# Token mixer: top-k attention, pooling and gated linear attention, with residual

A Trainium2 kernel in raw Bass, and a series of changes to it. Each change is traced through the code, then its result is given.

The kernel projects normalised tokens with float32r high and low parts of the weights, one `project` group per 128-row tile. A dynamic loop `Fori(0, 2)` with two blocks per trip overlaps four blocks of projections with seven `gla` stages for an even and an odd tile, spread over TensorE, ScalarE and Pool. An unrolled loop over `STEPS` = 48 then takes six heads of eight query tiles through logits in `pA` and `pB`, a masked softmax, transposes in banks 4, 5 and 7, and the product with `v` in bank 6. The mixed rows go through the output projection and a residual add. Engines are ordered by counted semaphores, with `Chain` ordering instructions of one engine among themselves.

## The inputs

The reference program's inputs, by name, type and shape:

~~~text
x: float32 [1, 1024, 1024]
norm_g: float32 [1, 1024]
w_in: float32 [1, 1024, 3540]
att_q_gain: float32 [1, 64]
att_k_gain: float32 [1, 64]
pool_w: float32 [1, 4, 64, 64]
pool_scale: float32 [1, 256]
gla_w_gate: float32 [1, 16, 192]
gla_b_gate: float32 [1, 192]
gla_out_gain: float32 [1, 96]
w_out: float32 [1, 1024, 1024]
~~~

## The kernel

This version passes the check below. Parts that the changes do not touch are left out, as marked.

~~~python
from contextlib import ExitStack
import numpy as np
import concourse.bass as bass
from concourse import mybir
F32 = mybir.dt.float32
F32R = mybir.dt.float32r
BF16 = mybir.dt.bfloat16
U32 = mybir.dt.uint32
I32 = mybir.dt.int32
U8 = mybir.dt.uint8
ALU = mybir.AluOpType
ACT = mybir.ActivationFunctionType
AX = mybir.AxisListType
P = 128
S = 1024
D = 1024
T = S // P
K = D // P
EPS = 1e-6
HEADS, HD = 6, 64
PAIRS = HEADS // 2
IH, IDIM = 4, 64
TOPK = 256
T0 = TOPK // P
TS = T - T0
GH, GK, GV, RANK = 4, 48, 96, 16
GP = 64
TAU = 16.0
CH = 64
WB = 384
NEG = -3.0e38
NEGM = -1.0e30
IDXW = IH * IDIM + IDIM + IH + RANK
C0 = IDXW
CW = 3 * WB
A0 = C0 + CW
AW = 4 * WB
B0 = A0 + AW
BW = 512
WCOLS = B0 + 2 * WB
BLOCK_AT = [0] + [C0 + WB * i for i in range(3)] + [A0 + WB * i for i in range(6)]
BLOCK_W = [IDXW] + [WB] * 8 + [BW - WB]
NBLK = len(BLOCK_W)
NC_UNITS = 3 * T
MOFF = [P * t * (t + 1) // 2 for t in range(T + 1)]
SOFF = [MOFF[t] - MOFF[T0] for t in range(T + 1)]
PADL = 16
CI, CC, CTI, CTS, CON, CCH, CNT, CW1 = 0, 128, 256, 384, 512, 640, 642, 674
CONSTS = 676
class Chain:
    def __init__(self, engine, sem, after_loop_wait=None):
        self.engine, self.sem, self.n, self.off = engine, sem, 0, 0
        self.after_loop_wait = after_loop_wait
    def step(self, ins):
        ins.then_inc(self.sem, 1)
        self.n += 1
    def wait(self):
        self.engine.wait_ge(self.sem, self.off + self.n)
        if self.after_loop_wait and not isinstance(self.off, int):
            self.after_loop_wait(self.engine)
    def link(self, ins):
        self.step(ins)
        self.wait()
    def loop(self, i, stride):
        self.off, self.began, self.stride = i * stride, self.n, stride
    def end(self, rounds):
        assert self.n - self.began == self.stride, (self.n - self.began, self.stride)
        self.off = 0
        self.n += self.stride * (rounds - 1)
def program(nc, d):
    ctx = ExitStack()
    with ctx:
        def sb(name, shape, dt=F32):
            return ctx.enter_context(nc.sbuf_tensor(name, shape, dt))
        def sem(name):
            return ctx.enter_context(nc.semaphore(name))
# ... lines 77 to 92 left out
        neghalf = sb("neghalf", [P, 32])
        qgain = sb("qgain", [P, HD])
        kgain = sb("kgain", [P, HD])
        gain_o = sb("gain_o", [P, GV])
        wg = sb("wg", [RANK + 1, GH * GK])
        pscale = sb("pscale", [P, 2])
        cnt = sb("cnt", [P, TS])
        pat = sb("pat", [P, TS], U32)
        cand = sb("cand", [P, TS], U32)
        inc = sb("inc", [P, TS], U32)
        bit = sb("bit", [P, TS], U32)
        need = sb("need", [P, TS])
        gss = sb("gss", [P, GH])
        grs = sb("grs", [P, GH])
        gdec = sb("gdec", [P, 4])
        dec = sb("dec", [P, 2, 4])
        mx = sb("mx", [P, 3])
        nmx = sb("nmx", [P, 3])
        rsum = sb("rsum", [P, PAIRS, T, 2])
        rinv = sb("rinv", [P, PAIRS, T, 2])
        ssq = sb("ssq", [P, 32])
        rqk = sb("rqk", [P, 32])
        kib = 1024
        placed = {}
        def place(items):
            with ExitStack() as layer:
                at = 0
                for name, shape, dt, first in sorted(items, key=lambda x: x[3]):
                    assert first >= at, (name, first, at)
                    if first > at:
                        layer.enter_context(nc.sbuf_tensor(f"gap_{name}", [P, first - at], U8))
                    placed[name] = layer.enter_context(nc.sbuf_tensor(name, shape, dt))
                    size = int(np.prod(shape[1:])) * {F32: 4, F32R: 4, BF16: 2, U8: 1}[dt]
                    at = first + (size + 31) // 32 * 32
                    placed.setdefault("top", 0)
                    placed["top"] = max(placed["top"], at)
        SC, RL, EV, GL = 124 * kib, 141 * kib, 150 * kib, 156 * kib
        place([("hT_hi", [P, K, S], F32R, 0), ("hT_lo", [P, K, S], F32R, 32 * kib),
# ... lines 131 to 179 left out
        whole = ctx.enter_context(nc.sbuf_tensor("region", [P, v_["top"]], U8))
        del whole
        pA = ctx.enter_context(nc.psum_tensor("pA", [P, 2, 512], F32))
        pB = ctx.enter_context(nc.psum_tensor("pB", [P, 2, 512], F32))
        p4, p5, p6, p7 = (ctx.enter_context(nc.psum_tensor(f"p{i}", [P, 512], F32)) for i in range(4, 8))
        bank = [pA[:, 0, :], pA[:, 1, :], pB[:, 0, :], pB[:, 1, :], p4[:, :], p5[:, :], p6[:, :], p7[:, :]]
        proj_c = nc.dram_tensor("proj_c", [S, CW], F32).ap()
        proj_a = nc.dram_tensor("proj_a", [S, AW], F32).ap()
        pool_d = nc.dram_tensor("pool_d", [2, P, S], F32).ap()
        gla_d = nc.dram_tensor("gla_d", [3, P, P + S], F32).ap()
# ... lines 190 to 232 left out
        SMALL = 8 * 16
        NU = NC_UNITS + 4 * T
        NDOT = TS * IH
        NBK = NU // 4 * 16
        OUT_ORDER = [3, 4, 5, 6, 7, 0, 1, 2]
        OUT_TILES = [0, 1, 2, 3, 6, 4, 5, 7]
        YB_BANK = [1, 3, 6, 7]
        def flat(ap):
            return ap.rearrange("p a n -> p (a n)")
        def tiles(t0, n=1):
            return slice(t0 * P, (t0 + n) * P)
        def idx_kept_after(t):
            return t + 1 if t < T0 else T0 + 2 * (t + 1 - T0)
        def groups(t):
            return [range(a, min(a + 4, t + 1)) for a in range(0, t + 1, 4)]
        STEPS = HEADS * T
        QK_ROUND = 10
        head_group, prob_group, gate_group, plan = {}, {}, {}, []
        group_no = 0
        for i in range(-1, STEPS + 4):
            todo = []
            if i == -1:
                todo += [("head", (0, n)) for n in range(4)]
            elif i // T + 1 < HEADS and 3 <= i % T < 7:
                todo.append(("head", (i // T + 1, i % T - 3)))
            if i > 3 and (i - 3) % (2 * T) == 0:
                todo += [("gate", ((i - 3) // (2 * T) - 1, n)) for n in range(2)]
            if 2 <= i < STEPS + 2:
                todo += [("prob", (i - 2, tuple(grp))) for grp in groups((i - 2) % T)]
            for kind, what in todo:
                {"head": head_group, "prob": prob_group, "gate": gate_group}[kind][what] = group_no + todo.index((kind, what))
            plan.append([(group_no + n, kind, what) for n, (kind, what) in enumerate(todo)])
            group_no += len(todo)
        by_act = [False] * group_no
        for todo in plan:
            for no, kind, what in todo:
                by_act[no] = kind != "gate" and no % 2 == 0
        def wait_kept(engine, no):
            engine.wait_ge(kept_act if by_act[no] else kept_dve, sum(a == by_act[no] for a in by_act[:no + 1]))
        def group_bank(no):
            return bank[(4, 5, 7)[no % 3]]
        def last_prob_group(s):
            return max(no for (step, _), no in prob_group.items() if step == s)
        def alone(engine):
            engine.sem_inc(passed, 1)
        @block.sync
        def _(sp):
            def load_w(n_at, width, k):
                return sp.dma_start(w_raw[:, k, 0:width], d["w"][k * P:(k + 1) * P, n_at:n_at + width])
            sp.dma_start(norm_g[:, :], d["norm_g"]).then_inc(const_in, 16)
            for k in range(K):
# ... lines 284 to 309 left out
            with sp.Fori(0, 2) as it:
                for b in range(2):
                    blk = it * 2 + b
                    for j in range(2):
                        sp.wait_ge(y_done, it * 4 + (2 * b + j) + 1)
                        sp.dma_start(gin[:, j, :], proj_c[bass.ds((blk * 2 + j) * P, P), :]).then_inc(gin_in[j], 16)
                    for t in range(T):
                        sp.wait_ge(proj_kept, it * 16 + (NC_UNITS + 8 * b + t + 1))
                        sp.dma_start(proj_a[tiles(t), bass.ds(blk * WB, WB)], evac[:, t % 4, :]).then_inc(spilled[t % 4], 16)
                        sp.wait_ge(w_ready, it * 16 + (K * (5 + b) + t + 1))
                        sp.dma_start(w_raw[:, t, :], d["w"][t * P:(t + 1) * P, bass.ds(blk * WB + (A0 + 2 * WB), WB)]).then_inc(w_in[t], 16)
                        if t in (0, 7):
                            j = t // 7
                            sp.wait_ge(y_kept, it * 4 + (2 * b + j + 2))
                            alone(sp)
                            sp.dma_start(gla_d[:, :, bass.ds((blk * 2 + j) * P, P)].rearrange("c p n -> p c n"),
# ... lines 326 to 334 left out
            for grp in range(4):
                o = HD * (grp % 2)
                sp.dma_start(wpd[o:o + HD, grp // 2, o:o + HD], d["pool_w"][grp]).then_inc(wpd_in, 16)
            def load_qk(p):
                for w in range(2):
                    sp.dma_start(raw_qk[:, w, :, :], proj_a[:, w * WB + p * P:w * WB + p * P + P].rearrange("(t p) n -> p t n", p=P)).then_inc(qk_in, 16)
# ... lines 341 to 345 left out
            def load_wo(n):
                k, half = n % K, n // K
                if n >= 4:
                    sp.wait_ge(wo_ready, n - 3)
                sp.dma_start(wo_raw[:, n % 4, :], d["w_out"][OUT_ORDER[k] * P:(OUT_ORDER[k] + 1) * P,
                                                            512 * half:512 * half + 512]).then_inc(wo_in[n % 4], 16)
            def swap(h):
                for half in range(2):
                    wait_kept(sp, head_group[h, 1 + 2 * half])
                    cols = slice(512 * half, 512 * half + 512)
                    for a, b in ((0, HD), (HD, 0)):
                        sp.dma_start(kT[a:a + HD, h % 2, 1, cols].bitcast(F32), kT[b:b + HD, h % 2, 0, cols].bitcast(F32)).then_inc(swapped[half], 16)
            swap(0)
            sp.wait_ge(pf_made, 8)
# ... lines 360 to 362 left out
            for u in range(4):
                sp.wait_ge(yb_done, u + 1)
                sp.dma_start(pool_d[u // 2, :, 512 * (u % 2):512 * (u % 2) + 512], zT[:, u // 2, 512 * (u % 2):512 * (u % 2) + 512]).then_inc(yb_out, 16)
            swap(1)
# ... lines 367 to 370 left out
            for h in range(2, HEADS):
                swap(h)
                if h == 2:
                    sp.wait_ge(yb_out, 4 * 16)
                    for n in range(K - PAIRS):
                        sp.dma_start(mix_raw[:, n, :], pool_d[n] if n < 2 else gla_d[n - 2, :, P:]).then_inc(mix_in, 16)
                if h == 3:
                    for n in range(8, 12):
# ... lines 379 to 382 left out
            def out_at(u):
                return (tiles(OUT_TILES[u]), slice(0, 512)) if u < T else (tiles(u - T), slice(512, 1024))
# ... lines 385 to 394 left out
        def _(pe):
            def project(out, t, buf, width, first_k=0, last_k=K, ready=None):
                for k in range(first_k, last_k):
                    if ready is not None:
                        pe.wait_ge(w_ready, ready + k + 1)
                    for n, (a, w) in enumerate(((hT_hi, w_hi), (hT_hi, w_lo), (hT_lo, w_hi))):
                        last = nc.tensor.matmul(out, a[:, k, tiles(t)], w[:, buf, k, 0:width],
                                                start=(k == 0 and n == 0), stop=(k == K - 1 and n == 2))
                return last
# ... lines 404 to 433 left out
            for n in range(1, 4):
                for t in range(T):
# ... lines 436 to 439 left out
                    if u >= 2:
                        pe.wait_ge(proj_kept, u - 1)
                    project(bank[4 + u % 2][:, 0:WB], t, n % 2, WB, ready=n * K if t == 0 else None).then_inc(proj_made, 1)
            pe.wait_ge(dots_relu, NDOT)
            pe.wait_ge(gla_clear, 1)
            def gla(stage_no, i, j, rounds):
                if stage_no == 1:
                    if j == 0:
# ... lines 448 to 450 left out
                if stage_no == 2:
                    pe.wait_ge(ggT_kept, i + 1)
                    nc.tensor.matmul(bank[1][:, 0:GH * GK], ggT[:, :], wg[:, :], start=True, stop=True).then_inc(z_made, 1)
                if stage_no == 3:
                    pe.wait_ge(nl_done, i + 1)
# ... lines 456 to 509 left out
            with pe.Fori(0, 2) as it:
                for b in range(2):
                    for t in range(T):
                        pe.wait_ge(proj_kept, it * 16 + (NC_UNITS + 8 * b + t - 1))
                        project(bank[4 + t % 2][:, 0:WB], t, b, WB, ready=it * 16 + K * (4 + b) if t == 0 else None).then_inc(proj_made, 1)
                        if t == 0:
                            gla(7, it * 4 + (2 * b - 1), 1, None)
# ... lines 517 to 522 left out
            for u in range(8):
# ... lines 524 to 538 left out
                for k in range(K):
                    if u == 0:
                        pe.wait_ge(w_ready, 8 * K + k + 1)
                    for n, (w, a) in enumerate(((w_hi, hT_hi), (w_hi, hT_lo), (w_lo, hT_hi))):
                        last = nc.tensor.matmul(bank[4 + u % 2], w[:, buf, k, col:col + P], a[:, k, 512 * half:512 * half + 512],
                                                start=(k == 0 and n == 0), stop=(k == K - 1 and n == 2))
                last.then_inc(pf_made, 1)
            def turn(no, kind, what):
                if no >= 3:
                    wait_kept(pe, no - 3)
                if kind == "head":
                    (h, n), w = what, what[1] % 2
                    sources = [qk_st[:, w, h % 2, 4 * (n // 2) + i, :] for i in range(4)]
                    if n == 0:
                        pe.wait_ge(qk_split, h + 1)
                elif kind == "prob":
                    sources = [prob[:, what[0] % 3, kt * P:(kt + 1) * P] for kt in what[1]]
                    pe.wait_ge(prob_done, what[0] + 1)
                else:
                    p, n = what
                    sources = [gate[:, 4 * n + i, p * P:(p + 1) * P] for i in range(4)]
                    pe.wait_ge(gate_done, p + 1)
                for n, src in enumerate(sources):
                    last = nc.tensor.transpose(group_bank(no)[:, n * P:(n + 1) * P], src, ident)
                last.then_inc(turned, 1)
            def logits(s):
                h, t = s // T, s % T
                if s >= 2:
                    pe.wait_ge(logits_read, s - 1)
                if t % 4 == 0:
                    half = t // 4
                    wait_kept(pe, head_group[h, 2 * half])
                    wait_kept(pe, head_group[h, 2 * half + 1])
                    pe.wait_ge(swapped[half], 32 * (h + 1))
                width = (t + 1) * P
                dst = (pA, pB)[s % 2]
                for c in range(0, width, 512):
                    w = min(512, width - c)
                    for m in range(2):
                        last = nc.tensor.matmul(dst[:, c // 512, 0:w], qT[:, h % 2, tiles(t)], kT[:, h % 2, m, c:c + w],
                                                start=(m == 0), stop=(m == 1))
                last.then_inc(logits_made, 1)
            def pv(s):
                h, t = s // T, s % T
                if s == 0:
                    pe.wait_ge(v_in, 16)
                if s >= 1:
                    pe.wait_ge(pv_kept, s)
                for grp in groups(t):
                    wait_kept(pe, prob_group[s, tuple(grp)])
                rows = slice(HD * (h % 2), HD * (h % 2) + HD)
                for kt in range(t + 1):
                    last = nc.tensor.matmul(bank[6][rows, 0:P], v[:, kt, HD * h:HD * h + HD],
                                            probT[:, s % 2, kt, :], start=(kt == 0), stop=(kt == t))
                last.then_inc(pv_made, 1)
            pe.wait_ge(pf_kept, 8)
            for group in plan[0]:
                turn(*group)
            pe.wait_ge(wpd_in, 4 * 16)
            for u in range(4):
                m, half = u // 2, u % 2
                pe.wait_ge(pooled_done, m + 1)
                if u == 3:
                    wait_kept(pe, 2)
                nc.tensor.matmul(bank[YB_BANK[u]], wpd[:, m, :], uT[:, m, PADL + 512 * half:PADL + 512 * half + 512],
                                 start=True, stop=True).then_inc(yb_made, 1)
            for i in range(STEPS + 3):
                if i < STEPS:
                    logits(i)
                if i == 2:
                    pe.wait_ge(yb_done, 4)
                for group in plan[i + 1]:
                    turn(*group)
                if i >= 3:
                    pv(i - 3)
            def out(t, k, w_hi_, w_lo_):
                for n, (a, w) in enumerate(((mix_hi, w_hi_), (mix_hi, w_lo_), (mix_lo, w_hi_))):
                    last = nc.tensor.matmul(bank[t], a[:, k, tiles(t)], w[:, k, :],
                                            start=(k == 0 and n == 0), stop=(k == K - 1 and n == 2))
                return last
            for k in range(K):
                pe.wait_ge(wo_ready, k + 1)
                pe.wait_ge(mixhi_ready, k + 1)
                pe.wait_ge(mixlo_ready, k + 1)
                for t in OUT_TILES:
                    if k == 0 and t == 0:
                        pe.wait_ge(logits_read, STEPS)
                    if k == 0 and t == 6:
                        for group in plan[STEPS + 4]:
                            turn(*group)
                        pe.wait_ge(pv_kept, STEPS)
                    if k == 0 and t in (4, 5, 7):
                        for no in range(group_no - 3, group_no):
# ... lines 632 to 644 left out
        def _(act):
            own = Chain(act, act_done)
            for t in range(T):
                act.wait_ge(x_in[t % 2], 16 * (t // 2 + 1))
                nc.scalar.activation(x_ring[:, t % 2, :], x_ring[:, t % 2, :], ACT.Square,
                                     accum_out=ssx[:, t:t + 1]).then_inc(x_squared, 1)
            for s, n in ((y_kept, 1), (y_out, 16)):
                act.sem_inc(s, n)
# ... lines 653 to 660 left out
            def relu(n):
                t = T0 + n // IH
                act.wait_ge(dots_made, n + 1)
                if n >= 2:
                    act.wait_ge(dots_added, n - 1)
                src = flat((pA, pB)[n % 2][:, :, :])
                nc.scalar.activation(relus[:, n % 2, 0:(t + 1) * P], src[:, 0:(t + 1) * P], ACT.Relu).then_inc(dots_relu, 1)
            def keep(u_off, u, t, func, spills):
                act.wait_ge(proj_made, u_off + (u + 1))
                if spills is not None:
                    act.wait_ge(spilled[u % 4], spills)
                nc.scalar.activation(evac[:, u % 4, :], bank[4 + u % 2][:, 0:WB], func,
                                     scale=rstd[:, t:t + 1]).then_inc(proj_kept, 1)
# ... lines 674 to 681 left out
            def turn_in(i, tile_at):
                nc.scalar.activation(ggs[:, :], gg[:, bass.ds(tile_at, 1), :].rearrange("p a n -> p (a n)"), ACT.Copy).then_inc(ggs_ready, 1)
            def gla(stage_no, i, j):
                if stage_no == 1:
                    act.wait_ge(ggT_made, i + 1)
                    nc.scalar.activation(ggT[0:RANK, :], bank[0][0:RANK, 0:P], ACT.Copy).then_inc(ggT_kept, 1)
                if stage_no == 2:
                    act.wait_ge(z_made, i + 1)
                    z = bank[1][:, 0:GH * GK].rearrange("p (h n) -> p h n", h=GH)
                    nc.scalar.activation(sp_r[:, :, :], z, ACT.Relu, scale=-1.0)
                    own.link(nc.scalar.activation(sp_a[:, :, :], z, ACT.Abs))
                    own.link(nc.scalar.activation(sp_a[:, :, :], sp_a[:, :, :], ACT.Exp, scale=-1.0))
                    nc.scalar.activation(sp_a[:, :, :], sp_a[:, :, :], ACT.Ln, bias=1.0).then_inc(sp_kept, 1)
                if stage_no == 3:
                    act.wait_ge(sums_made, i + 1)
                    upto = bank[2][:, 0:256].rearrange("p (h n) -> p h n", h=GH)[:, :, 0:GK]
                    after = bank[2][:, 256:512].rearrange("p (h n) -> p h n", h=GH)[:, :, 0:GK]
                    nc.scalar.activation(eb[:, :, :], upto, ACT.Exp, scale=-1.0 / TAU)
                    nc.scalar.activation(enb[:, :, :], upto, ACT.Exp, scale=1.0 / TAU)
                    nc.scalar.activation(ed[:, :, :], after, ACT.Exp, scale=-1.0 / TAU)
                    nc.scalar.activation(gdec[:, :], bank[0][:, 0:4], ACT.Exp, scale=-1.0 / TAU).then_inc(exps_kept, 1)
                if stage_no == 4:
                    act.wait_ge(qkT_made, i + 1)
                    src = bank[3].rearrange("p (a n) -> p a n", a=4)
                    nc.scalar.activation(qkT[:, j, 0:2, :], src[:, 0:2, :], ACT.Copy, scale=float(GK) ** -0.5)
                    nc.scalar.activation(qkT[:, j, 2:4, :], src[:, 2:4, :], ACT.Copy).then_inc(qkT_kept, 1)
                    for c in range(2):
                        last = nc.scalar.activation(flat(kv[:, j, c, :, :]), bank[6 + c][:, 0:2 * GV], ACT.Copy)
                    last.then_inc(kv_kept, 1)
                if stage_no == 5:
                    act.wait_ge(att_made, i + 1)
                    for hh in range(2):
                        dst = att[:, :, :].rearrange("p (a b) n -> p b a n", b=2)[:, hh]
                        src = bank[2 - hh][:, 0:2 * P].rearrange("p (a n) -> p a n", a=2)
                        for c in range(2):
                            r = slice(CH * c, CH * c + CH)
                            last = nc.scalar.activation(dst[r, :, r], src[r, :, r], ACT.Copy)
                    last.then_inc(att_kept, 1)
                if stage_no == 6:
                    act.wait_ge(o_made, i + 1)
                    for h in range(GH):
                        nc.scalar.activation(osq[:, h, :], bank[3 * (1 + h % 2)][:, GV * (h // 2):GV * (h // 2) + GV], ACT.Square,
                                             accum_out=gss[:, h:h + 1])
                    for hh in range(2):
                        last = nc.scalar.activation(osb[:, j, :, :].rearrange("p (a b) n -> p b a n", b=2)[:, hh],
                                                    bank[3 * (1 + hh)][:, 0:2 * GV].rearrange("p (a n) -> p a n", a=2), ACT.Copy)
                    last.then_inc(o_kept, 1)
                if stage_no == 7:
                    act.wait_ge(y_turned, i + 2)
                    act.wait_ge(y_out, i * 16 + 32)
                    nc.scalar.activation(flat(yT[:, :, :]), bank[3 * j][:, 0:3 * P], ACT.Copy).then_inc(y_kept, 1)
            with act.Fori(0, 2) as it:
                own.loop(it, 2 * 2 * 2)
                for b in range(2):
                    for t in range(T):
                        if t < 2:
                            if t == 1:
                                act.wait_ge(ggT_made, it * 4 + (2 * b + 1))
                            turn_in(None, it * 4 + (2 * b + t))
                        act_u = NC_UNITS + 8 * b + t
                        keep(it * 16, act_u, t, ACT.Copy, it * 64 + 16 * (act_u // 4))
                        if t == 0:
                            gla(7, it * 4 + (2 * b - 1), 1)
                        if t < 6:
                            gla(t + 1, it * 4 + 2 * b, 0)
                        if 0 < t < 7:
                            gla(t, it * 4 + (2 * b + 1), 1)
                        if t == 7:
                            gla(7, it * 4 + 2 * b, 0)
# ... lines 751 to 756 left out
            def squares(p):
                act.wait_ge(qk_in, p * 32 + 32)
                for w in range(2):
                    last = nc.scalar.activation(flat(sq[:, w, :, :]), flat(raw_qk[:, w, :, :]), ACT.Square)
                last.then_inc(qk_squared, 1)
            def mix_high(k):
                c = OUT_ORDER[k]
                if c >= PAIRS:
                    act.wait_ge(mix_in, 16 * (K - PAIRS))
                if k == 1:
                    act.wait_ge(pv_made, STEPS)
                if c < PAIRS:
                    act.wait_ge(mixA_done, c + 1)
                src = mix_raw[:, k, :] if c >= PAIRS else mixA[:, c, :]
                nc.scalar.activation(mix_hi[:, k, :], src, ACT.Copy).then_inc(mixhi_ready, 1)
            squares(0)
            for u in range(4, 8):
# ... lines 774 to 776 left out
                if u == 4:
                    act.wait_ge(qk_split, 2)
                    squares(1)
            def keep_groups(i):
                for no, kind, what in plan[i + 1]:
                    if by_act[no]:
                        act.wait_ge(turned, no + 1)
                        if kind == "head":
                            (h, n) = what
                            dst = (kT[:, h % 2, 0, :] if n % 2 else qT[:, h % 2, :])[:, 512 * (n // 2):512 * (n // 2) + 512]
                        else:
                            s, grp = what
                            dst = flat(probT[:, s % 2, grp[0]:grp[-1] + 1, :])
                            if s >= 2:
                                act.wait_ge(pv_made, s - 1)
                        nc.scalar.activation(dst, group_bank(no)[:, 0:dst.shape[-1]], ACT.Copy).then_inc(kept_act, 1)
            keep_groups(-1)
            act.wait_ge(z_in, 16)
            nc.scalar.activation(flat(gate[:, :, :]), flat(gate[:, :, :]), ACT.Silu).then_inc(gate_silu, 1)
            for i in range(STEPS + 4):
                if i >= 4:
                    s = i - 4
                    h, t = s // T, s % T
                    act.wait_ge(pv_made, s + 1)
                    if h >= 4:
                        act.wait_ge(mixA_done, h // 2 - 1)
                    rows = slice(HD * (h % 2), HD * (h % 2) + HD)
                    nc.scalar.activation(oT[(h // 2) % 2][rows, tiles(t)], bank[6][rows, 0:P], ACT.Copy).then_inc(pv_kept, 1)
                if i < STEPS:
                    h, t = i // T, i % T
                    act.wait_ge(max_ready, i + 1)
                    nc.scalar.activation(prob[:, i % 3, 0:(t + 1) * P], prob[:, i % 3, 0:(t + 1) * P], ACT.Exp,
                                         bias=nmx[:, i % 3:i % 3 + 1], accum_out=rsum[:, h // 2, t, h % 2:h % 2 + 1]).then_inc(prob_done, 1)
                if i < STEPS + 3:
                    keep_groups(i)
                if i == QK_ROUND:
                    act.wait_ge(qk_split, 4)
                    squares(2)
                if i == STEPS - 4:
                    mix_high(0)
            for k in range(1, K):
                mix_high(k)
        @block.vector
        def _(dve):
            own = Chain(dve, dve_done)
            link = own.link
            vec = nc.vector
# ... lines 824 to 845 left out
            for n in range(NDOT):
# ... lines 847 to 852 left out
                else:
                    dve.wait_ge(dots_added, n)
                    vec.scalar_tensor_tensor(out=sc, in0=relus[:, n % 2, 0:(t + 1) * P], scalar=wgt, in1=sc,
                                             op0=ALU.mult, op1=ALU.add).then_inc(dots_added, 1)
                if h == IH - 1:
                    dve.wait_ge(dots_added, n + 1)
# ... lines 859 to 861 left out
            def count(thresholds, op, dst):
                for t in range(T0, T):
                    at = thresholds if isinstance(thresholds, float) else thresholds[:, t - T0:t - T0 + 1]
                    last = vec.tensor_scalar(out=seen[:, SOFF[t]:SOFF[t + 1]], in0=scores[:, SOFF[t]:SOFF[t + 1]], scalar1=at,
                                             scalar2=None, op0=op, op1=ALU.add, accum_out=dst[:, t - T0:t - T0 + 1])
                link(last)
# ... lines 868 to 902 left out
            def keep(u):
                dve.wait_ge(pf_made, u + 1)
                m, half = u // 2, u % 2
                cols = slice(512 * half, 512 * half + 512)
                dst = uT[:, m, PADL + 512 * half:PADL + 512 * half + 512] if m < 2 else zT[:, m - 2, cols]
                vec.tensor_tensor(dst, bank[4 + u % 2], rstdB[:, cols], ALU.mult).then_inc(pf_kept, 1)
            def add_shifted(dst, src, shift, rows):
                link(vec.tensor_tensor(dst[rows, shift:PADL + S], src[rows, shift:PADL + S], src[rows, 0:PADL + S - shift], ALU.add))
# ... lines 911 to 928 left out
            def sums(p):
                dve.wait_ge(qk_squared, p + 1)
                vec.tensor_reduce(ssq[:, :], sq[:, :, :, :].rearrange("p w t (h n) -> p (w t h) n", h=2), axis=AX.X,
                                  op=ALU.add).then_inc(qk_summed, 1)
            keep(0)
            sums(0)
# ... lines 935 to 941 left out
            for u in range(6, 8):
                keep(u)
            def keep_groups(i):
                for no, kind, what in plan[i + 1]:
                    if by_act[no]:
                        continue
                    dve.wait_ge(turned, no + 1)
                    if kind == "gate":
                        p, n = what
                        cols = slice(512 * n, 512 * n + 512)
                        dve.wait_ge(pv_kept, (p + 1) * 2 * T)
                        vec.tensor_tensor(mixA[:, p, cols], group_bank(no), oT[p % 2][:, cols], ALU.mult).then_inc(kept_dve, 1)
                        if n == 1:
                            wait_kept(dve, no)
                            dve.sem_inc(mixA_done, 1)
                        continue
                    if kind == "head":
                        (h, n) = what
                        dst = (kT[:, h % 2, 0, :] if n % 2 else qT[:, h % 2, :])[:, 512 * (n // 2):512 * (n // 2) + 512]
                    else:
                        s, grp = what
                        dst = flat(probT[:, s % 2, grp[0]:grp[-1] + 1, :])
                        if s >= 2:
                            dve.wait_ge(pv_made, s - 1)
                    vec.tensor_copy(dst, group_bank(no)[:, 0:dst.shape[-1]]).then_inc(kept_dve, 1)
            keep_groups(-1)
            for u in range(4):
                m, half = u // 2, u % 2
                dve.wait_ge(yb_made, u + 1)
                dve.wait_ge(silu_done, u + 1)
                z = zT[:, m, 512 * half:512 * half + 512]
                vec.scalar_tensor_tensor(out=z, in0=bank[YB_BANK[u]], scalar=pscale[:, m:m + 1], in1=z, op0=ALU.mult, op1=ALU.mult).then_inc(yb_done, 1)
            def mix_low(k):
                c = OUT_ORDER[k]
                dve.wait_ge(mixhi_ready, k + 1)
                src = mix_raw[:, k, :] if c >= PAIRS else mixA[:, c, :]
                vec.tensor_tensor(mix_lo[:, k, :], src, mix_hi[:, k, :].bitcast(F32), ALU.subtract).then_inc(mixlo_ready, 1)
            g_all = gate[:, :, :].rearrange("p t (h n) -> p t h n", n=HD)
            for i in range(STEPS + 4):
                if i < STEPS:
                    t = i % T
                    width = (t + 1) * P
                    dve.wait_ge(logits_made, i + 1)
                    if i >= 3:
                        dve.wait_ge(turned, last_prob_group(i - 3) + 1)
                    vec.tensor_tensor_reduce(out=prob[:, i % 3, 0:width], in0=flat((pA, pB)[i % 2][:, :, :])[:, 0:width],
                                             in1=mask[:, MOFF[t]:MOFF[t + 1]], scale=1.0, scalar=NEG, op0=ALU.add, op1=ALU.max,
                                             accum_out=mx[:, i % 3:i % 3 + 1]).then_inc(logits_read, 1)
                    dve.wait_ge(logits_read, i + 1)
                    vec.tensor_scalar(nmx[:, i % 3:i % 3 + 1], mx[:, i % 3:i % 3 + 1], -1.0, None, ALU.mult).then_inc(max_ready, 1)
                if i % (2 * T) == 1 and i > 1:
                    p = i // (2 * T) - 1
                    dve.wait_ge(prob_done, (p + 1) * 2 * T)
# ... lines 995 to 997 left out
                    vec.tensor_tensor(g, g, rinv[:, p, :, :, None].broadcast_to([P, T, 2, HD]), ALU.mult).then_inc(gate_done, 1)
                keep_groups(i)
                if i == QK_ROUND + 1:
                    sums(2)
                if i == STEPS - 3:
                    mix_low(0)
            for k in range(1, K):
                mix_low(k)
            for u in range(2 * T):
                dve.wait_ge(out_made, u + 1)
                dve.wait_ge(res_in[u % 4], 16 * (u // 4 + 1))
                if u >= 4:
                    dve.wait_ge(out_out[u % 4], 16 * (u // 4))
                vec.tensor_tensor(outb[:, u % 4, :], bank[OUT_TILES[u] if u < T else u - T], res[:, u % 4, :], ALU.add).then_inc(out_added, 1)
        @block.gpsimd
        def _(pool):
# ... lines 1014 to 1016 left out
            def split_w(buf, k, width, arrived):
                pool.wait_ge(w_in[k], arrived)
                if not isinstance(arrived, int):
                    alone(pool)
                link(gp.tensor_scalar(w_hi[:, buf, k, 0:width], w_raw[:, k, 0:width], 1.0, 1.0, ALU.mult, ALU.mult))
                gp.tensor_tensor(w_lo[:, buf, k, 0:width], w_raw[:, k, 0:width], w_hi[:, buf, k, 0:width].bitcast(F32),
                                 ALU.subtract).then_inc(w_ready, 1)
# ... lines 1024 to 1041 left out
            def gla(stage_no, i, j, rounds):
                if stage_no == 2:
                    pool.wait_ge(sp_kept, i + 1)
                    gp.tensor_tensor(nl[:, :, 0:GK], sp_a[:, :, :], sp_r[:, :, :], ALU.add).then_inc(nl_done, 1)
                if stage_no == 3:
                    pool.wait_ge(exps_kept, i + 1)
                    pool.wait_ge(gin_in[j], rounds * 16 + 16)
                    q = gin[:, j, 0:GH * GK].rearrange("p (h n) -> p h n", h=GH)
                    k = gin[:, j, GH * GK:2 * GH * GK].rearrange("p (h n) -> p h n", h=GH)
                    gp.tensor_tensor(qs[:, :, 0:GK], q, eb[:, :, :], ALU.mult)
                    gp.tensor_tensor(ks[:, :, 0:GK], k, enb[:, :, :], ALU.mult)
                    gp.tensor_tensor(kd[:, :, 0:GK], k, ed[:, :, :], ALU.mult)
                    gp.tensor_scalar(dec[:, j, :], gdec[:, :], 1.0, 1.0, ALU.mult, ALU.mult).then_inc(scaled_done, 1)
                if stage_no == 4:
                    pool.wait_ge(kv_kept, i + 1)
                    pool.wait_ge(scaled_done, i + 1)
                    alone(pool)
                    if j == 0:
                        link(gp.tensor_scalar(flat(state[:, 0, :, :]), flat(state[:, 4, :, :]), 1.0, 1.0, ALU.mult, ALU.mult))
                    for c in range(2):
                        n = 2 * j + c
                        for p in range(2):
                            own.step(gp.tensor_scalar(state[:, n + 1, p, :], state[:, n, p, :], dec[:, j, 2 * p + c:2 * p + c + 1], 1.0, ALU.mult, ALU.mult))
                        own.wait()
                        own.step(gp.tensor_tensor(flat(state[:, n + 1, :, :]), flat(state[:, n + 1, :, :]), flat(kv[:, j, c, :, :]), ALU.add))
                        own.wait()
                    pool.sem_inc(state_done, 1)
                if stage_no == 5:
                    pool.wait_ge(att_kept, i + 1)
                    alone(pool)
                    gp.affine_select(out=att[:, :, :], in_=att[:, :, :], compare_op=ALU.is_ge, fill=0.0, base=0,
                                     pattern=[[0, GH], [1, P]], channel_multiplier=-1).then_inc(masked_done, 1)
                if stage_no == 6:
                    pool.wait_ge(o_kept, i + 1)
                    alone(pool)
                    link(gp.tensor_scalar(grs[:, :], gss[:, :], 1.0 / GV, EPS, ALU.mult, ALU.add))
                    link(gp.tensor_tensor(grs[:, :], grs[:, :], neghalf[:, 0:GH], ALU.pow))
                    link(gp.tensor_tensor(osb[:, j, :, :], osb[:, j, :, :], grs[:, :, None].broadcast_to([P, GH, GV]), ALU.mult))
                    link(gp.tensor_tensor(osb[:, j, :, :], osb[:, j, :, :], gain_o[:, None, :].broadcast_to([P, GH, GV]), ALU.mult))
                    z = gin[:, j, 2 * WB:3 * WB]
                    gp.tensor_tensor(flat(osb[:, j, :, :]), flat(osb[:, j, :, :]), z, ALU.mult).then_inc(y_done, 1)
            with pool.Fori(0, 2) as it:
                own.loop(it, 2 * (K + 1 + 2 * 6 + 2 * 4))
                for b in range(2):
                    pool.wait_ge(proj_made, it * 16 + T * (3 + b))
                    for t in range(T):
                        split_w((b + 1) % 2, t, WB, it * 32 + 16 * (6 + b))
                        if t < 7:
                            gla(t + 1, it * 4 + 2 * b, 0, it * 2 + b)
                        if t > 0:
                            gla(t, it * 4 + (2 * b + 1), 1, it * 2 + b)
                own.end(2)
            for i in range(4):
                pool.wait_ge(spilled[i], NBK)
            link(gp.memset(wpd[:, :, :], 0.0))
            pool.sem_inc(wpd_clear, 1)
            pool.wait_ge(proj_made, T * 7)
            for k in range(K):
                split_w(1, k, BLOCK_W[9], 16 * 10)
            def norm_qk(p):
                pool.wait_ge(qk_in, p * 32 + 32)
                pool.wait_ge(qk_summed, p + 1)
                link(gp.tensor_scalar(rtmp[:, :], ssq[:, :], 1.0 / HD, EPS, ALU.mult, ALU.add))
                link(gp.tensor_tensor(rqk[:, :], rtmp[:, :], neghalf[:, :], ALU.pow))
                link(gp.tensor_scalar(rqk[:, 0:2 * T], rqk[:, 0:2 * T], HD ** -0.5, 1.0, ALU.mult, ALU.mult))
# ... lines 1107 to 1113 left out
            def split_qk(h):
                if h >= 2:
                    pool.wait_ge(turned, head_group[h - 2, 3] + 1)
                for w in range(2):
                    st = qk_st[:, w, h % 2, :, :]
                    src = sq[:, w, :, HD * (h % 2):HD * (h % 2) + HD]
                    link(gp.tensor_scalar(st[:, :, 0:HD].bitcast(F32R), src, 1.0, 1.0, ALU.mult, ALU.mult))
                    last = gp.tensor_tensor(st[:, :, HD:P], src, st[:, :, 0:HD], ALU.subtract)
                last.then_inc(qk_split, 1)
            def split_wo(n, hi, lo):
                pool.wait_ge(wo_in[n % 4], 16 * (n // 4 + 1))
                k = n % K
                link(gp.tensor_scalar(hi[:, k, :], wo_raw[:, n % 4, :], 1.0, 1.0, ALU.mult, ALU.mult))
                gp.tensor_tensor(lo[:, k, :], wo_raw[:, n % 4, :], hi[:, k, :].bitcast(F32), ALU.subtract).then_inc(wo_ready, 1)
# ... lines 1128 to 1143 left out
def kernel(x, norm_g, w_in, att_q_gain, att_k_gain, pool_w, pool_scale, gla_w_gate, gla_b_gate,
# ... lines 1145 to 1147 left out
    def cols(a, b):
        return np.asarray(w_in)[0][:, a:b]
    def rows(a, n):
        return np.ascontiguousarray(np.broadcast_to(np.asarray(a).reshape(1, n), (P, n)))
# ... lines 1152 to 1182 left out
    d = {n: nc.dram_tensor(f"in_{n}", a.shape, F32, kind="ExternalInput").ap() for n, a in arrays.items()}
    d["out"] = nc.dram_tensor("out_dram", (S, D), F32, kind="ExternalOutput").ap()
# ... lines 1185 to 1188 left out
~~~

## The check

Each version is built for the chip and then run in the instruction-level simulator with its race detector on. The run must end, and the outputs must be finite and agree with the reference within bounds. A version can fail by a data race (a PSUM bank conflict among them), a semaphore race, a deadlock, NaN or inf, wrong values, a read of memory that it has not written, or a refusal by the build. The simulator fills memory that was never written with NaN and refuses most reads of bytes that still belong to an earlier tile.

## Change 1, to the kernel above

~~~diff
--- before.py
+++ after.py
@@ -102,7 +102,7 @@
         inc = sb("inc", [P, TS], U32)
         bit = sb("bit", [P, TS], U32)
         need = sb("need", [P, TS])
-        gss = sb("gss", [P, GH])
+        gss = sb("gss", [P, 2, GH])
         grs = sb("grs", [P, GH])
         gdec = sb("gdec", [P, 4])
         dec = sb("dec", [P, 2, 4])
@@ -721,7 +721,7 @@
                     act.wait_ge(o_made, i + 1)
                     for h in range(GH):
                         nc.scalar.activation(osq[:, h, :], bank[3 * (1 + h % 2)][:, GV * (h // 2):GV * (h // 2) + GV], ACT.Square,
-                                             accum_out=gss[:, h:h + 1])
+                                             accum_out=gss[:, j, h:h + 1])
                     for hh in range(2):
                         last = nc.scalar.activation(osb[:, j, :, :].rearrange("p (a b) n -> p b a n", b=2)[:, hh],
                                                     bank[3 * (1 + hh)][:, 0:2 * GV].rearrange("p (a n) -> p a n", a=2), ACT.Copy)
@@ -1074,7 +1074,7 @@
                 if stage_no == 6:
                     pool.wait_ge(o_kept, i + 1)
                     alone(pool)
-                    link(gp.tensor_scalar(grs[:, :], gss[:, :], 1.0 / GV, EPS, ALU.mult, ALU.add))
+                    link(gp.tensor_scalar(grs[:, :], gss[:, j, :], 1.0 / GV, EPS, ALU.mult, ALU.add))
                     link(gp.tensor_tensor(grs[:, :], grs[:, :], neghalf[:, 0:GH], ALU.pow))
                     link(gp.tensor_tensor(osb[:, j, :, :], osb[:, j, :, :], grs[:, :, None].broadcast_to([P, GH, GV]), ALU.mult))
                     link(gp.tensor_tensor(osb[:, j, :, :], osb[:, j, :, :], gain_o[:, None, :].broadcast_to([P, GH, GV]), ALU.mult))
@@ -1086,9 +1086,11 @@
                     pool.wait_ge(proj_made, it * 16 + T * (3 + b))
                     for t in range(T):
                         split_w((b + 1) % 2, t, WB, it * 32 + 16 * (6 + b))
+                        if t == 5:
+                            gla(5, it * 4 + (2 * b + 1), 1, it * 2 + b)
                         if t < 7:
                             gla(t + 1, it * 4 + 2 * b, 0, it * 2 + b)
-                        if t > 0:
+                        if 0 < t != 5:
                             gla(t, it * 4 + (2 * b + 1), 1, it * 2 + b)
                 own.end(2)
             for i in range(4):
~~~

The change gives `gss` one row set per `j` and, in round `t == 5` on Pool, runs the odd tile's stage 5 before the even tile's stage 6. Two things are to be checked: whether Pool has read `gss[:, j, :]` before ScalarE writes that half for the next block, and whether the moved stage's wait on `att_kept` can be met without Pool's later stage 6.

ScalarE's stage 6 writes `gss[:, 0, h:h + 1]` in round 5 and `gss[:, 1, h:h + 1]` in round 6, so the odd tile's sums never touch the half read for the even tile. A half is rewritten one block later. Pool's read sits in a `link`, complete before Pool proceeds, and both reads (rounds 5 and 6) precede round 7's `split_w`, which brings `w_ready` to `it * 16 + 8 * (5 + b) + 8`.

TensorE's next block waits at `t == 0` through `ready=it * 16 + K * (4 + b)` for the same number: 48 after block 0, 56 after block 1. Its `proj_made` releases ScalarE's `keep` in round 0, five rounds ahead of the first rewrite. Each half is free in time.

The moved call waits for the odd `att_kept`. ScalarE issues it in round 5 behind waits on `proj_made`, `spilled`, `o_made` and `att_made`. The even `masked_done` is from Pool's round 4, and the odd `scaled_done` and `state_done` from rounds 3 and 4. Pool's stage 6 signals `y_done`, and none of those waits names it.

Verdict: it passes the check.

Result: the version passed the check.

## Change 2, on top of change 1

~~~diff
--- before.py
+++ after.py
@@ -246,6 +246,9 @@
         def groups(t):
             return [range(a, min(a + 4, t + 1)) for a in range(0, t + 1, 4)]
         STEPS = HEADS * T
+        TILE_ORDER = [0, 7, 1, 6, 2, 5, 3, 4]
+        def tile_of(s):
+            return TILE_ORDER[s % T]
         QK_ROUND = 10
         head_group, prob_group, gate_group, plan = {}, {}, {}, []
         group_no = 0
@@ -258,7 +261,7 @@
             if i > 3 and (i - 3) % (2 * T) == 0:
                 todo += [("gate", ((i - 3) // (2 * T) - 1, n)) for n in range(2)]
             if 2 <= i < STEPS + 2:
-                todo += [("prob", (i - 2, tuple(grp))) for grp in groups((i - 2) % T)]
+                todo += [("prob", (i - 2, tuple(grp))) for grp in groups(tile_of(i - 2))]
             for kind, what in todo:
                 {"head": head_group, "prob": prob_group, "gate": gate_group}[kind][what] = group_no + todo.index((kind, what))
             plan.append([(group_no + n, kind, what) for n, (kind, what) in enumerate(todo)])
@@ -562,11 +565,12 @@
                     last = nc.tensor.transpose(group_bank(no)[:, n * P:(n + 1) * P], src, ident)
                 last.then_inc(turned, 1)
             def logits(s):
-                h, t = s // T, s % T
+                h, t = s // T, tile_of(s)
                 if s >= 2:
                     pe.wait_ge(logits_read, s - 1)
-                if t % 4 == 0:
-                    half = t // 4
+                for half in range(2):
+                    if s % T != min(n for n in range(T) if TILE_ORDER[n] // 4 >= half):
+                        continue
                     wait_kept(pe, head_group[h, 2 * half])
                     wait_kept(pe, head_group[h, 2 * half + 1])
                     pe.wait_ge(swapped[half], 32 * (h + 1))
@@ -579,7 +583,7 @@
                                                 start=(m == 0), stop=(m == 1))
                 last.then_inc(logits_made, 1)
             def pv(s):
-                h, t = s // T, s % T
+                h, t = s // T, tile_of(s)
                 if s == 0:
                     pe.wait_ge(v_in, 16)
                 if s >= 1:
@@ -796,19 +800,19 @@
             for i in range(STEPS + 4):
                 if i >= 4:
                     s = i - 4
-                    h, t = s // T, s % T
+                    h, t = s // T, tile_of(s)
                     act.wait_ge(pv_made, s + 1)
                     if h >= 4:
                         act.wait_ge(mixA_done, h // 2 - 1)
                     rows = slice(HD * (h % 2), HD * (h % 2) + HD)
                     nc.scalar.activation(oT[(h // 2) % 2][rows, tiles(t)], bank[6][rows, 0:P], ACT.Copy).then_inc(pv_kept, 1)
+                if i < STEPS + 3:
+                    keep_groups(i)
                 if i < STEPS:
-                    h, t = i // T, i % T
+                    h, t = i // T, tile_of(i)
                     act.wait_ge(max_ready, i + 1)
                     nc.scalar.activation(prob[:, i % 3, 0:(t + 1) * P], prob[:, i % 3, 0:(t + 1) * P], ACT.Exp,
                                          bias=nmx[:, i % 3:i % 3 + 1], accum_out=rsum[:, h // 2, t, h % 2:h % 2 + 1]).then_inc(prob_done, 1)
-                if i < STEPS + 3:
-                    keep_groups(i)
                 if i == QK_ROUND:
                     act.wait_ge(qk_split, 4)
                     squares(2)
@@ -979,7 +983,7 @@
             g_all = gate[:, :, :].rearrange("p t (h n) -> p t h n", n=HD)
             for i in range(STEPS + 4):
                 if i < STEPS:
-                    t = i % T
+                    t = tile_of(i)
                     width = (t + 1) * P
                     dve.wait_ge(logits_made, i + 1)
                     if i >= 3:
~~~

Each head's query tiles are now taken in `TILE_ORDER`, with the waits for key halves adapted, and ScalarE runs `keep_groups(i)` before the step's `Exp`. Two things are to be checked: whether every bank `logits(s)` writes in the first steps holds no `YB_BANK` result still to be read, and whether `keep_groups(i)` waits only on `turned` and `pv_made` counts reachable before that `Exp`.

`logits(0)` takes tile 0, width 128, and writes bank 0. `logits(1)` takes `TILE_ORDER[1]` = 7, width 1024, and its loop over `c` writes `pB[:, 0, :]` and `pB[:, 1, :]`, banks 2 and 3. `YB_BANK = [1, 3, 6, 7]` places the result of `u` = 1 in bank 3, which VectorE reads as `in0=bank[YB_BANK[u]]`.

TensorE's `pe.wait_ge(yb_done, 4)` stands at `i == 2`, after `logits(2)`. At `s` = 1 there is no `logits_read` wait. The half waits name head groups 0 to 3 and `swapped` at 32. VectorE keeps groups 1 and 3 in `keep_groups(-1)`, before its `yb_done` loop, and `swap(0)` follows those two groups. TensorE therefore knows VectorE only up to group 3, and may write bank 3 during or before the `u` = 1 read. The Trainium skill's "PSUM — Partial Sum Buffer" page makes such a pair a collision with wrong data.

`keep_groups(i)` is not at fault: its `prob` turns need `prob_done` of `i - 1`, given by `Exp` two rounds earlier, and its own wait is for `pv_made` of `i - 3`, already awaited above.

Verdict: it fails with a data race.

Result: the version failed with a data race.

~~~text
PsumBankConflict: PSUM bank conflict (core 0): PE WRITE(pB) and the earlier DVE READ(pB) both use PSUM bank 3, partitions 0-31, and nothing orders them: the earlier instruction is DVE instruction #495 and engine PE is only synchronized with DVE instructions through #493. Two engines may not access one 2048-byte PSUM bank within the same 32-partition quadrant at the same time, reads included and whether or not their bytes overlap (here partitions 0-127 on DVE and 0-127 on PE): the bank is one single-ported RAM per partition and the hardware does not arbitrate. On trn2 the NEFF runs to completion and NRT reports TRAINIUM_NC_ERROR_TYPE_PSUM_COLLISION (NRT_EXEC_COMPLETED_WITH_ERR, code 1004), a colliding read can return corrupted data and a colliding Activation or DVE write is mostly dropped; measured for every pairing of a PE write, an Activation read or write and a DVE read or write in one block, clean across quadrants and across banks. Order the two with a semaphore wait, or put them on different banks. (neuron-cc's scheduler fences such pairs, in a pass concourse does not run; Tile serializes the accesses to each PSUM bank.)
[cut]
~~~

## Change 3, on top of change 1

~~~diff
--- before.py
+++ after.py
@@ -246,6 +246,9 @@
         def groups(t):
             return [range(a, min(a + 4, t + 1)) for a in range(0, t + 1, 4)]
         STEPS = HEADS * T
+        TILE_ORDER = [0, 7, 1, 6, 2, 5, 3, 4]
+        def tile_of(s):
+            return TILE_ORDER[s % T]
         QK_ROUND = 10
         head_group, prob_group, gate_group, plan = {}, {}, {}, []
         group_no = 0
@@ -258,7 +261,7 @@
             if i > 3 and (i - 3) % (2 * T) == 0:
                 todo += [("gate", ((i - 3) // (2 * T) - 1, n)) for n in range(2)]
             if 2 <= i < STEPS + 2:
-                todo += [("prob", (i - 2, tuple(grp))) for grp in groups((i - 2) % T)]
+                todo += [("prob", (i - 2, tuple(grp))) for grp in groups(tile_of(i - 2))]
             for kind, what in todo:
                 {"head": head_group, "prob": prob_group, "gate": gate_group}[kind][what] = group_no + todo.index((kind, what))
             plan.append([(group_no + n, kind, what) for n, (kind, what) in enumerate(todo)])
@@ -562,11 +565,12 @@
                     last = nc.tensor.transpose(group_bank(no)[:, n * P:(n + 1) * P], src, ident)
                 last.then_inc(turned, 1)
             def logits(s):
-                h, t = s // T, s % T
+                h, t = s // T, tile_of(s)
                 if s >= 2:
                     pe.wait_ge(logits_read, s - 1)
-                if t % 4 == 0:
-                    half = t // 4
+                for half in range(2):
+                    if s % T != min(n for n in range(T) if TILE_ORDER[n] // 4 >= half):
+                        continue
                     wait_kept(pe, head_group[h, 2 * half])
                     wait_kept(pe, head_group[h, 2 * half + 1])
                     pe.wait_ge(swapped[half], 32 * (h + 1))
@@ -579,7 +583,7 @@
                                                 start=(m == 0), stop=(m == 1))
                 last.then_inc(logits_made, 1)
             def pv(s):
-                h, t = s // T, s % T
+                h, t = s // T, tile_of(s)
                 if s == 0:
                     pe.wait_ge(v_in, 16)
                 if s >= 1:
@@ -603,10 +607,10 @@
                 nc.tensor.matmul(bank[YB_BANK[u]], wpd[:, m, :], uT[:, m, PADL + 512 * half:PADL + 512 * half + 512],
                                  start=True, stop=True).then_inc(yb_made, 1)
             for i in range(STEPS + 3):
+                if i == (2 if max(TILE_ORDER[:2]) < 4 else 0):
+                    pe.wait_ge(yb_done, 4)
                 if i < STEPS:
                     logits(i)
-                if i == 2:
-                    pe.wait_ge(yb_done, 4)
                 for group in plan[i + 1]:
                     turn(*group)
                 if i >= 3:
@@ -796,19 +800,19 @@
             for i in range(STEPS + 4):
                 if i >= 4:
                     s = i - 4
-                    h, t = s // T, s % T
+                    h, t = s // T, tile_of(s)
                     act.wait_ge(pv_made, s + 1)
                     if h >= 4:
                         act.wait_ge(mixA_done, h // 2 - 1)
                     rows = slice(HD * (h % 2), HD * (h % 2) + HD)
                     nc.scalar.activation(oT[(h // 2) % 2][rows, tiles(t)], bank[6][rows, 0:P], ACT.Copy).then_inc(pv_kept, 1)
+                if i < STEPS + 3:
+                    keep_groups(i)
                 if i < STEPS:
-                    h, t = i // T, i % T
+                    h, t = i // T, tile_of(i)
                     act.wait_ge(max_ready, i + 1)
                     nc.scalar.activation(prob[:, i % 3, 0:(t + 1) * P], prob[:, i % 3, 0:(t + 1) * P], ACT.Exp,
                                          bias=nmx[:, i % 3:i % 3 + 1], accum_out=rsum[:, h // 2, t, h % 2:h % 2 + 1]).then_inc(prob_done, 1)
-                if i < STEPS + 3:
-                    keep_groups(i)
                 if i == QK_ROUND:
                     act.wait_ge(qk_split, 4)
                     squares(2)
@@ -979,7 +983,7 @@
             g_all = gate[:, :, :].rearrange("p t (h n) -> p t h n", n=HD)
             for i in range(STEPS + 4):
                 if i < STEPS:
-                    t = i % T
+                    t = tile_of(i)
                     width = (t + 1) * P
                     dve.wait_ge(logits_made, i + 1)
                     if i >= 3:
~~~

Query tiles follow `TILE_ORDER`, ScalarE runs `keep_groups(i)` before `Exp`, and TensorE's `yb_done` wait moves ahead of `logits(0)`. Two things are to be checked: whether all four `yb_done` increments can arrive without any work TensorE issues after that wait, and whether `logits(s)` waits for each half of `qT` and `kT`, including `swapped`, before the first tile that reads it.

The four `yb_made` products are issued ahead of TensorE's loop, behind `pf_kept` 8, `wpd_in`, `pooled_done` and, at `u == 3`, group 2 of `plan[0]`, turned earlier. VectorE runs `keep_groups(-1)` and the whole loop that increments `yb_done` before its first `dve.wait_ge(logits_made, i + 1)`. ScalarE's loop opens on `max_ready`, which comes from that later VectorE step. The `zT` halves guarded by `silu_done` come from products already counted in `pf_kept` 8.

So `yb_done` reaches 4 with no logits issued. As `max(TILE_ORDER[:2])` is 7, the wait stands at `i == 0`, and `logits(1)`, which fills banks 2 and 3, follows every read of `YB_BANK = [1, 3, 6, 7]`.

For the halves, the `min` gives 0 for half 0 and 1 for half 1, since `TILE_ORDER[1] // 4` is 1. Tile 0 reads columns 0 to 127 only. Tile 7, first to need half 1, waits for groups 2 and 3 (`qT` and `kT` columns 512 to 1023) and for `swapped[1]` at `32 * (h + 1)`, two copies of 16 per head. Tiles 1, 6, 2, 5, 3 and 4 come afterwards.

Verdict: it passes the check.

Result: the version passed the check.

## Change 4, on top of change 3

~~~diff
--- before.py
+++ after.py
@@ -246,7 +246,7 @@
         def groups(t):
             return [range(a, min(a + 4, t + 1)) for a in range(0, t + 1, 4)]
         STEPS = HEADS * T
-        TILE_ORDER = [0, 7, 1, 6, 2, 5, 3, 4]
+        TILE_ORDER = list(range(T))
         def tile_of(s):
             return TILE_ORDER[s % T]
         QK_ROUND = 10
@@ -607,10 +607,10 @@
                 nc.tensor.matmul(bank[YB_BANK[u]], wpd[:, m, :], uT[:, m, PADL + 512 * half:PADL + 512 * half + 512],
                                  start=True, stop=True).then_inc(yb_made, 1)
             for i in range(STEPS + 3):
-                if i == (2 if max(TILE_ORDER[:2]) < 4 else 0):
-                    pe.wait_ge(yb_done, 4)
                 if i < STEPS:
                     logits(i)
+                if i == 2:
+                    pe.wait_ge(yb_done, 4)
                 for group in plan[i + 1]:
                     turn(*group)
                 if i >= 3:
~~~

`TILE_ORDER` becomes ascending and the `yb_done` wait returns to `i == 2` after `logits(2)`, while ScalarE's `keep_groups(i)` stays before `Exp`. Two things are to be checked: whether the banks written by TensorE before that wait exclude every `YB_BANK` result VectorE has yet to read, and whether `keep_groups(i)` ahead of `Exp` waits on nothing that needs that step's `prob_done`.

With ascending tiles `logits(0)`, `logits(1)` and `logits(2)` have widths 128, 256 and 384, so `c` takes only 0. They write `pA[:, 0, ...]`, `pB[:, 0, ...]` and `pA[:, 0, ...]`: banks 0, 2 and 0. `YB_BANK` is 1, 3, 6 and 7. `plan[1]` and `plan[2]` are empty, because `prob` groups begin at `i` = 2 and the next `head` groups at 3, and `pv` into bank 6 begins at `i` = 3. The first turns after the products follow `pe.wait_ge(yb_done, 4)`, and `logits(4)`, the first to reach bank 1, comes two rounds later. No pending result is overwritten.

`Exp` of round `i` brings `prob_done` to `i + 1`. The `prob` groups of `keep_groups(i)` belong to step `i - 2`, and their turns wait for `prob_done` of `i - 1`. The `pv_made` wait of `s - 1` equals `i - 3`, already taken at the top of that round. A turn may also wait for group `no - 3` kept by VectorE, whose round needs `logits_made` of `i + 1`, older `turned` counts, `pv_made` of `i - 3`, in a gate round `pv_kept` of `i - 3` (given at the top of ScalarE's round) and, at `i % (2 * T) == 1`, `prob_done` of `i - 1`. None of these needs the current `Exp`.

Verdict: it passes the check.

Result: the version passed the check.
